# A change to a kernel

A Trainium2 kernel in Tile. Each change is traced through the code before it is run; then its result is given, and at the end why.

## The inputs

From the reference program:

~~~python
D_MODEL = 2048
BATCH = 1
SEQ = 256
DEPTH = 1
N_BRANCH = 4
BRANCH_W = 1024
POOL_W = BRANCH_W
POOL_WINDOWS = (2, 4, 8, 16)
POOL_GROUPS = len(POOL_WINDOWS)
POOL_GW = POOL_W // POOL_GROUPS
SGU_W = BRANCH_W
SGU_HEADS = 8
SGU_HD = SGU_W // SGU_HEADS
CHUNK = 128
N_Q_HEADS = 16
N_KV_HEADS = 2
Q_PER_KV = N_Q_HEADS // N_KV_HEADS
HEAD_DIM = 64
ATTN_W = N_Q_HEADS * HEAD_DIM
KV_W = N_KV_HEADS * HEAD_DIM
WINDOW = 128
BLOCK = 128
NUM_BUCKETS = 32
MAX_DISTANCE = 128
CONV_W = BRANCH_W
CONV_K = 31
ALPHA = (2 * DEPTH) ** 0.25
BETA = (8 * DEPTH) ** -0.25
LN_EPS = 1e-5
IN_SPLITS = (POOL_W, POOL_W,
             SGU_W, SGU_W, SGU_W,
             ATTN_W, KV_W, KV_W, ATTN_W,
             2 * CONV_W, CONV_W,
             N_BRANCH * D_MODEL)
D_IN = sum(IN_SPLITS)
SPLIT_POINTS = [int(p) for p in np.cumsum(IN_SPLITS)[:-1]]
MEM_LEN = 256
EPS = 1e-6
NEG = -1e30
BIG = 1e30
NSA_HEADS = 8
NSA_KV_HEADS = 2
NSA_GROUP = NSA_HEADS // NSA_KV_HEADS
NSA_DK = 128
def setup_inputs(seed=0):
    out = dict(first_inputs(seed))
    for name, value in second_inputs(seed + 1).items():
        if name != "x":
            out[name + "_2"] = value
    return out
def setup_inputs(seed=0):
    import zlib
    import numpy as np
    out = dict(_drawn_inputs(seed))
    spreads = {}
    factors = {'pool_scale': 5.426,
     'sgu_ln_g': 8.0,
     'sgu_ln_b': 8.0,
     'sgu_b': 4.556,
     'attn_sinks': 8.0,
     'rel_bias': 4.983,
     'conv_b': 8.0,
     'conv_ln_g': 6.306,
     'conv_ln_b': 6.868,
     'g_q_2': 3.012,
     'g_kc_2': 7.906,
     'g_ks_2': 5.666,
     'g_kw_2': 5.455,
     'b_gk_2': 3.682,
     'g_gla_out_2': 3.175,
     'g_cross_2': 8.0,
     'g_mem_2': 8.0,
     'g_cq_2': 8.0,
     'g_ck_2': 8.0,
     'g_ffn_2': 8.0}
    for name, (base, spread) in spreads.items():
        noise = np.random.default_rng([zlib.crc32(name.encode()), seed]).standard_normal(out[name].shape)
        drawn = base * np.exp(spread * noise) if base else spread * noise
        out[name] = jnp.asarray(drawn.astype(out[name].dtype))
    for name, factor in factors.items():
        out[name] = (out[name] * factor).astype(out[name].dtype)
    return out
~~~

## The kernel

This version passes the check below. Parts that the changes do not touch are left out, as marked.

~~~python
import math
import itertools
from contextlib import ExitStack
import concourse.bass as bass
import concourse.tile as tile
from concourse import mybir
from concourse.masks import make_identity
from concourse._compat import with_exitstack
F32 = mybir.dt.float32
F32R = mybir.dt.float32r
BF16 = mybir.dt.bfloat16
AF = mybir.ActivationFunctionType
ALU = mybir.AluOpType
AX = mybir.AxisListType
PSUM = bass.MemoryType.PSUM
P = 128
T = 256
D = 2048
W = 1024
DFF = 5632
NFF = DFF // P
CONV_K = 31
ALPHA = 2 ** 0.25
LN_EPS = 1e-5
EPS = 1e-6
NCMP = 15
TM = 552
@with_exitstack
def tile_two_blocks(ctx: ExitStack, tc: tile.TileContext, a: dict, out, parts=(1, 2)):
    nc = tc.nc
    V, S, PE, G = nc.vector, nc.scalar, nc.tensor, nc.gpsimd
    cst = ctx.enter_context(tc.tile_pool(name="cst", bufs=1))
    st = ctx.enter_context(tc.tile_pool(name="st", bufs=3))
    ev = ctx.enter_context(tc.tile_pool(name="ev", bufs=4))
    sm = ctx.enter_context(tc.tile_pool(name="sm", bufs=4))
    pacc = ctx.enter_context(tc.tile_pool(name="pacc", bufs=2, space=PSUM))
    pps = ctx.enter_context(tc.tile_pool(name="pps", bufs=4, space=PSUM))
    ident = cst.tile([P, P], F32, name="ident")
    make_identity(nc, ident)
    ones = cst.tile([P, P], F32, name="ones")
    V.memset(ones, 1.0)
    eps = cst.tile([P, 3], F32, name="eps")
    V.memset(eps[:, 0:1], LN_EPS)
    V.memset(eps[:, 1:2], EPS)
    V.memset(eps[:, 2:3], EPS * P)
    def hi(offset=5000):
        return tc.high_priority(offset=offset)
    chains = []
    def chain(g):
        if next(g, chains) is not chains:
            chains.append(g)
        return g
    def tick():
        for g in list(chains):
            if next(g, chains) is chains:
                chains.remove(g)
    def finish(*gs):
        for g in gs or list(chains):
            for _ in g:
                pass
            if g in chains:
                chains.remove(g)
    def load_half(src, n=1024, cuts=1):
        wf = st.tile([P, 1024], F32, name="wf", bufs=4)
        wh = st.tile([P, 1024], F32R, name="wh")
        wl = st.tile([P, 1024], F32R, name="wl")
        with hi():
            for c in range(cuts):
                sl = slice(c * n // cuts, (c + 1) * n // cuts)
                nc.sync.dma_start(wf[:, sl], src[:, sl])
                S.copy(wh[:, sl], wf[:, sl])
                V.tensor_sub(wl[:, sl], wf[:, sl], wh[:, sl].bitcast(F32))
        return wh, wl
    def load_w(src):
        return [load_half(src[:, 0:1024]), load_half(src[:, 1024:2048])]
    def split(dst, src):
        S.copy(dst[:, :, 0:T], src)
        V.tensor_sub(dst[:, :, T:2 * T], src, dst[:, :, 0:T].bitcast(F32))
    def new_acc():
        return pacc.tile([P, 2, 512], F32, name="acc")
    def ps_tile():
        return pps.tile([P, 512], F32, name="ps")
    def cm_block(acc, e, w, nk, x, k0=0, first=True, last=True):
        wh, wl, o = w
        for k in range(nk):
            lhs = slice(o + k * P, o + (k + 1) * P)
            begin, end = first and k == 0, last and k == nk - 1
            if not end:
                PE.matmul(acc[:, e, :], lhsT=wh[:, lhs], rhs=x(k0 + k), start=begin, stop=False)
                PE.matmul(acc[:, e, 0:T], lhsT=wl[:, lhs], rhs=x(k0 + k)[:, 0:T], start=False, stop=False)
            else:
                PE.matmul(acc[:, e, 0:T], lhsT=wl[:, lhs], rhs=x(k0 + k)[:, 0:T], start=False, stop=False)
                PE.matmul(acc[:, e, :], lhsT=wh[:, lhs], rhs=x(k0 + k), start=begin, stop=True)
    def cm_pair(srcs, x, pre=None):
        acc = new_acc()
        for i in range(2):
            for e, src in enumerate(srcs):
                wh, wl = pre if pre is not None and (i, e) == (0, 0) else load_half(src[:, 1024 * i:1024 * (i + 1)])
                cm_block(acc, e, (wh, wl, 0), 8, x, k0=8 * i, first=i == 0, last=i == 1)
                tick()
        return acc
    def cm_sum(dst, acc, n=2):
        lo = ev.tile([P, 2, T], F32, name="lo", bufs=2)
        with hi():
            S.copy(lo[:, :n, :], acc[:, :n, T:2 * T])
            return V.tensor_add(dst, acc[:, :n, 0:T], lo[:, :n, :])
    def tm_part(acc, src, g0, g1, nk, n, x):
        for g in range(g0, g1):
            wh, wl = load_half(src(g // 2)[:, (g % 2) * 2 * n:(g % 2 + 1) * 2 * n], 2 * n)
            for kk in range(2):
                k = g * 2 + kk
                cols = slice(kk * n, (kk + 1) * n)
                for h in range(2):
                    xh = x(k)[:, h * P:(h + 1) * P]
                    xl = x(k)[:, T + h * P:T + (h + 1) * P]
                    PE.matmul(acc[:, h, :n], lhsT=xh, rhs=wh[:, cols], start=k == 0, stop=False)
                    PE.matmul(acc[:, h, :n], lhsT=xh, rhs=wl[:, cols], start=False, stop=False)
                    PE.matmul(acc[:, h, :n], lhsT=xl, rhs=wh[:, cols], start=False, stop=k == nk - 1)
            tick()
    def tm_chunk(src, nk, n, x):
        acc = new_acc()
        tm_part(acc, src, 0, nk // 2, nk, n, x)
        return acc
    def rsqrt(dst, src, bias, scale):
        S.activation(dst, src, AF.Sqrt, bias=bias, scale=scale)
        V.reciprocal(dst, dst)
    def bc(ap, n):
        return ap.unsqueeze(2).to_broadcast([ap.shape[0], ap.shape[1], n])
    def bc_mid(ap, n):
        return ap.unsqueeze(1).to_broadcast([ap.shape[0], n, ap.shape[1]])
    act = ctx.enter_context(tc.tile_pool(name="act", bufs=2))
    rbp = ctx.enter_context(tc.tile_pool(name="rbp", bufs=1))
    x16 = ctx.enter_context(tc.tile_pool(name="x16", bufs=1))
    mkv = ctx.enter_context(tc.tile_pool(name="mkv", bufs=1))
    yact_ctx = ExitStack()
    ctx.enter_context(yact_ctx)
    yact = yact_ctx.enter_context(tc.tile_pool(name="yact", bufs=2))
    def act_pair(pool, name):
        t = [pool.tile([P, 8, 512], F32R, name=name) for _ in range(2)]
        return t, (lambda k: t[k // 8][:, k % 8, :])
    def row_bc(pool, name, src, n, **kw):
        t = pool.tile([P, n], F32, name=name, **kw)
        nc.sync.dma_start(t, src.partition_broadcast(P))
        return t
    def block1():
        with ExitStack() as c1:
            sd = c1.enter_context(tc.tile_pool(name="sd", bufs=3))
            s8 = c1.enter_context(tc.tile_pool(name="s8", bufs=4))
            def s8t():
                return s8.tile([P, 8, T], F32, name="s8")
            pv = mkv.tile([P, 280], F32, name="cv")
            xt, x = act_pair(act, "xa")
            pre = None
            for q in range(8):
                xs = ev.tile([P, 2, T], F32, name="ev")
# ... lines 156 to 163 left out
            def sec(col, j, pre=None):
                b = col // P + 2 * j
                return cm_pair([a["win"][b], a["win"][b + 1]], x, pre)
            def silu_sec(col, pre=None, after=None):
                g = s8t()
                for j in range(4):
                    acc = sec(col, j, pre if j == 0 else None)
                    sl = slice(2 * j, 2 * j + 2)
                    cm_sum(g[:, sl, :], acc)
                    sg = ev.tile([P, 2, T], F32, name="ev")
                    S.activation(sg, g[:, sl, :], AF.Sigmoid)
                    last = V.tensor_mul(g[:, sl, :], g[:, sl, :], sg)
                    if after is not None:
                        after(last, j)
                return g
            def yt():
                t = yact.tile([P, 8, 512], F32R, name="ya")
                return t, (lambda k: t[:, k, :])
            ga = silu_sec(1024, pre)
            mixt, mixx = yt()
            with tc.tile_pool(name="poolp", bufs=1) as pp:
                inv = row_bc(pp, "inv", a["inv"], 64).rearrange("p (g t) -> p g t", g=4)
                for hf in range(2):
                    ap = pp.tile([P, 4, 272], F32, name="ap", bufs=2)
# ... lines 188 to 191 left out
                    b0 = pp.tile([P, 4, 272], F32, name="b0")
                    b1 = pp.tile([P, 4, 272], F32, name="b1")
# ... lines 194 to 202 left out
                    for o, s in got:
                        gi = 2 * hf + o // 2
                        m = ev.tile([P, 2, T], F32, name="ev")
# ... lines 206 to 210 left out
            lnr = s8.tile([P, 2, W], F32, name="s8")
            nc.sync.dma_start(lnr[:, 0, :], a["sgu_ln_g"].partition_broadcast(P))
            nc.sync.dma_start(lnr[:, 1, :], a["sgu_ln_b"].partition_broadcast(P))
            sw = s8.tile([P, 2, 8, P], F32, name="s8")
# ... lines 215 to 218 left out
            v = s8.tile([P, 2, W], F32, name="s8")
            vv = mkv.tile([P, 2, P], F32, name="ck")
            for n in range(3):
                acc = tm_chunk(lambda g: a["wvv"][n, g], 16, 384, x)
                with hi():
                    if n < 2:
# ... lines 225 to 228 left out
            for h in range(2):
                bs = sm.tile([P, 2, 6], F32, name="bs")
                mv = sm.tile([P, 2], F32, name="mv")
                for i in range(2):
                    V.bn_stats(bs[:, i, :], v[:, h, i * 512:(i + 1) * 512])
                V.bn_aggr(mv, bs)
                rsqrt(mv[:, 1:2], mv[:, 1:2], eps[:, 0:1], 1.0)
                V.tensor_scalar(v[:, h, :], v[:, h, :], mv[:, 0:1], mv[:, 1:2], op0=ALU.subtract, op1=ALU.mult)
                V.tensor_mul(v[:, h, :], v[:, h, :], lnr[:, 0, :])
                V.tensor_add(v[:, h, :], v[:, h, :], lnr[:, 1, :])
            ug = silu_sec(4096)
            yat, ya = yt()
            pw = load_w(a["poolw"])
            for g in range(4):
# ... lines 243 to 246 left out
                t = ev.tile([P, 2, T], F32, name="ev")
# ... lines 248 to 251 left out
            for j in range(4):
                acc = sec(2048, j)
                t = ev.tile([P, 2, T], F32, name="ev")
# ... lines 255 to 257 left out
            for j in range(4):
# ... lines 259 to 265 left out
                sp = ev.tile([P, 2, T], F32, name="ev")
                V.tensor_add(sp.rearrange("p e (n t) -> p e n t", n=2), psv.rearrange("p e (n t) -> p e n t", n=2),
                             sw[:, 1, 2 * j:2 * j + 2, :].unsqueeze(2).to_broadcast([P, 2, 2, P]))
                V.tensor_mul(sp, sp, ug[:, 2 * j:2 * j + 2, :])
                split(ybt[:, 2 * j:2 * j + 2, :], sp)
            c2 = ExitStack()
            c1.enter_context(c2)
            cp = c2.enter_context(tc.tile_pool(name="cp", bufs=1))
            glu = cp.tile([P, 8, 286], F32, name="glu")
            V.memset(glu[:, :, 0:30], 0.0)
            cy = s8t()
            for j in range(4):
                sg = ev.tile([P, 2, T], F32, name="ev")
                cm_sum(sg, sec(8448, j))
                S.activation(sg, sg, AF.Sigmoid)
                t = ev.tile([P, 2, T], F32, name="ev")
                cm_sum(t, sec(7424, j))
                V.tensor_mul(glu[:, 2 * j:2 * j + 2, 30:], t, sg)
            taps = iter([(c, k) for c in range(8) for k in range(CONV_K)])
            def conv(last, n):
                with tc.issue_after(last.ins):
                    for c, k in itertools.islice(taps, n):
                        y, w = cy[:, c, :], cw[:, c, k:k + 1]
                        if k == 0:
                            V.tensor_scalar(y, glu[:, c, 0:T], w, cb[:, c:c + 1], op0=ALU.mult, op1=ALU.add)
                        else:
                            V.scalar_tensor_tensor(y, glu[:, c, k:k + T], w, y, op0=ALU.mult, op1=ALU.add)
            gd = silu_sec(9472, after=lambda last, j: conv(last, 8))
            merged = x16.tile([P, 16, T], F32, name="x16")
            def merge(i, y, first=False, after=None):
                for j in range(8):
                    g = ev.tile([P, 2, T], F32, name="ev")
                    cm_sum(g, sec(10496 + i * D, j))
                    S.activation(g, g, AF.Sigmoid)
                    acc = new_acc()
                    for e, (wh, wl) in enumerate(load_w(a["wbr"][i, j])):
                        cm_block(acc, e, (wh, wl, 0), 8, y)
                    p = ev.tile([P, 2, T], F32, name="ev")
                    cm_sum(p, acc)
                    m = merged[:, 2 * j:2 * j + 2, :]
                    if first:
                        last = V.tensor_mul(m, g, p)
                    else:
                        V.tensor_mul(p, p, g)
                        last = V.tensor_add(m, m, p)
                    if after is not None:
                        after(last, j)
            merge(0, ya, first=True, after=lambda last, j: conv(last, 14))
            ap_ = c2.enter_context(tc.tile_pool(name="ap", bufs=2))
            kT = ev.tile([P, T], F32, name="ev")
            kd = ap_.tile([P, 2, T], F32, name="kd", bufs=1)
            sink = row_bc(ap_, "sink", a["sinks"], 16, bufs=1)
            acc = cm_pair([a["win"][6144 // P]], x)
            cm_sum(kT.unsqueeze(1), acc, n=1)
            V.tensor_copy(kd[0:64, 0, :], kT[0:64, :])
            V.tensor_copy(kd[64:128, 1, :], kT[64:128, :])
            nc.sync.dma_start(kd[64:128, 0, :], kT[0:64, :])
            nc.sync.dma_start(kd[0:64, 1, :], kT[64:128, :])
            qT = s8t()
            for j in range(4):
                conv(cm_sum(qT[:, 2 * j:2 * j + 2, :], sec(5120, j)), 10)
            gc = silu_sec(6400, after=lambda last, j: conv(last, 10))
            yct, yc = yt()
            def weights(b):
                kv = b // 4
                bt = ap_.tile([P, 2, T], F32, name="bt")
                nc.sync.dma_start(bt, a["bias"][:, 2 * b:2 * b + 2, :])
                G.affine_select(out=bt, in_=bt, pattern=[[0, 2], [-1, T]], compare_op=ALU.is_ge, fill=-1e30,
                                base=P, channel_multiplier=1)
                G.affine_select(out=bt, in_=bt, pattern=[[0, 2], [1, T]], compare_op=ALU.is_ge, fill=-1e30,
                                base=-1, channel_multiplier=-1)
                pr = ap_.tile([P, 2, 384], F32, name="pr")
                for hh in range(2):
                    rows = slice(64 * hh, 64 * hh + 64)
                    ps = ps_tile()
                    PE.matmul(ps[:, 0:P], lhsT=qT[rows, b, 0:P], rhs=kd[rows, kv, 0:P], start=True, stop=True)
                    PE.matmul(ps[:, P:384], lhsT=qT[rows, b, P:T], rhs=kd[rows, kv, :], start=True, stop=True)
                    V.scalar_tensor_tensor(pr[:, hh, 0:P], ps[:, 0:P], 0.125, bt[:, hh, P:T], op0=ALU.mult, op1=ALU.add)
                    V.scalar_tensor_tensor(pr[:, hh, P:384], ps[:, P:384], 0.125, bt[:, hh, :], op0=ALU.mult, op1=ALU.add)
                stt = sm.tile([P, 4, 4], F32, name="stt")
                m, l, es = stt[:, 0, :], stt[:, 1, :], stt[:, 2, :]
                m2 = m.rearrange("p (h n) -> p h n", h=2)
                sk = bc(sink[:, 2 * b:2 * b + 2], 2)
                V.tensor_reduce(m2[:, :, 0:1], pr[:, :, 0:P], axis=AX.X, op=ALU.max)
                V.tensor_reduce(m2[:, :, 1:2], pr[:, :, P:384], axis=AX.X, op=ALU.max)
                V.tensor_tensor(m2, m2, sk, op=ALU.max)
                V.tensor_sub(es.rearrange("p (h n) -> p h n", h=2), sk, m2)
                V.tensor_scalar_mul(m, m, -1.0)
                S.activation(es, es, AF.Exp)
                for hh in range(2):
                    for n, sl in enumerate((slice(0, P), slice(P, 384))):
                        i = 2 * hh + n
                        S.activation(pr[:, hh, sl], pr[:, hh, sl], AF.Exp, bias=m[:, i:i + 1], accum_out=l[:, i:i + 1])
                V.tensor_add(l, l, es)
                V.reciprocal(l, l)
                for hh in range(2):
                    for n, sl in enumerate((slice(0, P), slice(P, 384))):
                        i = 2 * hh + n
                        V.tensor_scalar_mul(pr[:, hh, sl], pr[:, hh, sl], l[:, i:i + 1])
                return pr
            def attention():
                prs = {0: weights(0)}
                yield
                for b in range(8):
                    kv = b // 4
                    if b < 7:
                        prs[b + 1] = weights(b + 1)
                    yield
                    yield
                    pr = prs.pop(b)
                    pts = []
                    for hh in range(2):
                        pt = ps_tile()
                        for n in range(3):
                            PE.transpose(pt[:, n * P:(n + 1) * P], pr[:, hh, n * P:(n + 1) * P], ident)
                        pts.append(ap_.tile([P, 384], F32, name="pts"))
                        S.copy(pts[hh], pt[:, :384])
                    yield
                    po = ps_tile()
                    for hh in range(2):
                        o = po[64 * hh:64 * hh + 64, 0:T]
                        PE.matmul(o, lhsT=vv[:, 0, kv * 64:kv * 64 + 64], rhs=pts[hh][:, 0:T], start=True, stop=False)
                        PE.matmul(o[:, P:T], lhsT=vv[:, 1, kv * 64:kv * 64 + 64], rhs=pts[hh][:, T:384], start=False,
                                  stop=True)
                    yo = ap_.tile([P, 1, T], F32, name="yo", bufs=1)
                    V.tensor_mul(yo[:, 0, :], po[:, 0:T], gc[:, b, :])
                    split(yct[:, b:b + 1, :], yo)
                    yield
                    yield
            att = chain(attention())
            merge(1, yb, after=lambda last, j: conv(last, 4))
            finish(att)
            ydt, yd = yt()
            t = sd.tile([P, T], F32, name="sd")
            V.tensor_reduce(t, cy.rearrange("p c t -> p t c"), axis=AX.X, op=ALU.add)
            ps = ps_tile()
            PE.matmul(ps[:, 0:T], lhsT=ones, rhs=t, start=True, stop=True)
            V.scalar_tensor_tensor(cy, bc_mid(ps[:, 0:T], 8), -1.0 / W, cy, op0=ALU.mult, op1=ALU.add)
            ps = ps_tile()
            for j in range(4):
                sq = sd.tile([P, 2, T], F32, name="sd")
                S.activation(sq, cy[:, 2 * j:2 * j + 2, :], AF.Square)
                V.tensor_add(sq[:, 0, :], sq[:, 0, :], sq[:, 1, :])
                PE.matmul(ps[:, 0:T], lhsT=ones, rhs=sq[:, 0, :], start=j == 0, stop=j == 3)
            rs = sd.tile([P, T], F32, name="sd")
            rsqrt(rs, ps[:, 0:T], eps[:, 0:1], 1.0 / W)
            for j in range(4):
                sl = slice(2 * j, 2 * j + 2)
                V.tensor_mul(cy[:, sl, :], cy[:, sl, :], bc_mid(rs, 2))
                for c in (2 * j, 2 * j + 1):
                    V.tensor_scalar(cy[:, c, :], cy[:, c, :], cg[:, c:c + 1], cbb[:, c:c + 1], op0=ALU.mult, op1=ALU.add)
                sg = sd.tile([P, 2, T], F32, name="sd")
                S.activation(sg, cy[:, sl, :], AF.Sigmoid)
                V.tensor_mul(sg, sg, cy[:, sl, :])
                V.tensor_mul(sg, sg, gd[:, sl, :])
                split(ydt[:, sl, :], sg)
            merge(2, yc)
            mt = [yact.tile([P, 8, 512], F32R, name="ya") for _ in range(2)]
            def merged_split(last, j):
                with hi():
                    split(mt[j // 4][:, (2 * j) % 8:(2 * j) % 8 + 2, :], merged[:, 2 * j:2 * j + 2, :])
            merge(3, yd, after=merged_split)
        return lambda k: mt[k // 8][:, k % 8, :]
    def out_proj(x1, wname, nk, y, alpha=None, done=None):
        accs = {}
        ng = nk // 2
        order = [(0, 0, ng // 2), (1, 0, ng // 2), (0, ng // 2, ng), (1, ng // 2, ng), (2, 0, ng), (3, 0, ng)]
        for n, g0, g1 in order:
            if g0 == 0:
                accs[n] = new_acc()
            acc = accs[n]
            tm_part(acc, lambda g: a[wname][n, g], g0, g1, nk, 512, y)
            if g1 < ng:
                continue
            sl = slice(n * 512, (n + 1) * 512)
            with hi():
                if alpha is None:
                    for h in range(2):
                        V.tensor_add(x1[:, h, sl], x1[:, h, sl], acc[:, h, :])
                else:
                    V.scalar_tensor_tensor(x1[:, :, sl], x1[:, :, sl], alpha, acc, op0=ALU.mult, op1=ALU.add)
            if done is not None:
                done(n, sl)
    def late_rms(pool, xin, g, dst):
        ss = sm.tile([P, 2, 4], F32, name="lss", bufs=1)
        rb = rbp.tile([P, T], F32, name="lrb")
        def done(n, sl):
            with hi():
                xg = pool.tile([P, 2, 512], F32, name="lxg", bufs=2)
                V.tensor_mul(xg, xin[:, :, sl], bc_mid(g[:, sl], 2))
                for q in range(2):
                    ps = ps_tile()
                    for e in range(2):
                        for h in range(2):
                            PE.transpose(ps[:, e * T + h * P:e * T + (h + 1) * P],
                                         xg[:, h, (2 * q + e) * P:(2 * q + e + 1) * P], ident)
                    k = 4 * n + 2 * q
                    split(dst[k // 8][:, k % 8:k % 8 + 2, :], ps.rearrange("p (e t) -> p e t", e=2))
                for h in range(2):
                    S.activation(xg[:, h, :], xin[:, h, sl], AF.Square, accum_out=ss[:, h, n:n + 1])
        def fin():
            with hi():
                r = sm.tile([P, 2], F32, name="lr")
                V.tensor_reduce(r, ss, axis=AX.X, op=ALU.add)
                rsqrt(r, r, eps[:, 1:2], 1.0 / D)
                t = ev.tile([P, 2, P], F32, name="ev")
                ps = ps_tile()
                for h in range(2):
                    V.tensor_scalar_mul(t[:, h, :], ones, r[:, h:h + 1])
                    PE.matmul(ps[:, h * P:(h + 1) * P], lhsT=t[:, h, :], rhs=ident, start=True, stop=True)
                V.tensor_copy(rb, ps[:, 0:T])
            return rb
        return done, fin
    def rms_to(xin, gname, dst):
        with tc.tile_pool(name="rn", bufs=2) as rp:
            g = row_bc(rp, "grow", a[gname], D, bufs=1)
            hr = []
            for h in range(2):
                r = rp.tile([P, D], F32, name="hrow")
                ss = sm.tile([P, 1], F32, name="ss")
                S.activation(r, xin[:, h, :], AF.Square, accum_out=ss)
                rsqrt(ss, ss, eps[:, 1:2], 1.0 / D)
                V.scalar_tensor_tensor(r, xin[:, h, :], ss, g, op0=ALU.mult, op1=ALU.mult)
                hr.append(r)
# ... lines 490 to 496 left out
    def chan_rms(xT, g, n):
        for o in range(0, n, 512):
            w = min(512, n - o)
            sq = ev.tile([P, 512], F32, name="ev")
            S.activation(sq[:, :w], xT[:, o:o + w], AF.Square)
            yield
            ps = ps_tile()
            PE.matmul(ps[:, :w], lhsT=ones, rhs=sq[:, :w], start=True, stop=True)
            r = ev.tile([P, 512], F32, name="ev")
            rsqrt(r[:, :w], ps[:, :w], eps[:, 1:2], 1.0 / P)
            V.scalar_tensor_tensor(xT[:, o:o + w], xT[:, o:o + w], g, r[:, :w], op0=ALU.mult, op1=ALU.mult)
    def query_rms(acc, qT, j, g, ss, rb=None):
        t = qT[:, 2 * j:2 * j + 2, :]
        cm_sum(t, acc)
        if rb is not None:
            V.tensor_mul(t, t, bc_mid(rb, 2))
        sq = ev.tile([P, 2, T], F32, name="ev")
        S.activation(sq, t, AF.Square)
        yield
        pq = ps_tile()
        for e in range(2):
            for h in range(2):
                c = 2 * e + h
                PE.matmul(pq[:, c:c + 1], lhsT=sq[:, e, h * P:(h + 1) * P], rhs=ones[:, 0:1], start=True, stop=True)
        V.tensor_copy(ss[:, 4 * j:4 * j + 4], pq[:, 0:4])
        V.tensor_scalar_mul(t, t, g)
    pv2 = cst.tile([P, 6], F32, name="pv2")
    ck = mkv.tile([P, 4, T], F32, name="ck")
    cv = mkv.tile([P, 2, 512], F32, name="cv")
    def memory_norm():
        nc.sync.dma_start(pv2, a["pv2"])
        ht, hx = act_pair(act, "xa")
        with tc.tile_pool(name="mem", bufs=1) as mp:
            mem = mp.tile([P, 2, D], F32, name="mem")
            nc.sync.dma_start(mem, a["mem"])
            rms_to(mem, "g_mem", ht)
        return hx
    def memory_kv(hx):
        for j in range(2):
            acc = cm_pair([a["wck"][2 * j], a["wck"][2 * j + 1]], hx)
            cm_sum(ck[:, 2 * j:2 * j + 2, :], acc)
            chain(chan_rms(ck[:, 2 * j:2 * j + 2, :].rearrange("p h t -> p (h t)"), pv2[:, 5:6], 512))
        acc = tm_chunk(lambda g: a["wcv"][0, g], 16, 512, hx)
        S.copy(cv, acc)
        finish()
    def mixers(x1):
        ht, hx = act_pair(yact, "ya")
        with hi():
            rms_to(x1, "g_mix", ht)
        with ExitStack() as c2:
            t8 = c2.enter_context(tc.tile_pool(name="t8", bufs=1))
            gates = t8.tile([P, 2, 24], F32, name="gates")
            bg = row_bc(t8, "bg", a["b_gate"], 24)
            valid = t8.tile([P, 2], F32, name="valid")
            nc.sync.dma_start(valid, a["valid"])
            kl = t8.tile([P, 4, T], F32, name="kl")
            la = t8.tile([P, 2, 2, 512], F32R, name="la")
            lm = t8.tile([P, 7, P], BF16, name="lm")
            mm = t8.tile([P, 9, P], F32R, name="mm")
            xk = t8.tile([P, 4, P], F32, name="xk")
            dq = t8.tile([P, 8], F32, name="dq")
            ssg = t8.tile([P, 8], F32, name="ssg")
            aT = t8.tile([17, T], F32, name="aT")
            ks = t8.tile([P, 4, T], F32, name="ks")
            vc = t8.tile([NCMP, 2, P], F32, name="vc")
            qT = t8.tile([P, 8, T], F32, name="qT")
            rq = t8.tile([P, 16], F32, name="rq")
            kcT = t8.tile([P, 2 * NCMP], F32, name="kcT")
            dist = t8.tile([P, T], F32, name="dist")
            tm = t8.tile([P, 2, TM], F32, name="tm")
            blh = act.tile([P, 2, 32, 60], F32R, name="xa")
            vr = act.tile([P, 2, 2, W], F32, name="xa")
            vl, rl = vr[:, 0], vr[:, 1]
            vs, vw = tm[:, :, 40:296], tm[:, :, 296:552]
            gv = gates.rearrange("p n (h c) -> p c h n", c=3)
            def sec(b):
                return cm_pair([a["win2"][b], a["win2"][b + 1]], hx)
            for n in range(2):
                acc = tm_chunk(lambda g: a["wtm"][n, g], 16, 276, hx)
                with hi():
                    S.copy(tm[:, :, n * 276:(n + 1) * 276], acc[:, :, :276])
            nc.sync.dma_start(dist, a["dist"])
            for q in range(2):
                t = ev.tile([P, 512], F32, name="ev")
# ... lines 581 to 583 left out
            for q in range(3):
                t = ev.tile([P, 384], F32, name="ev")
# ... lines 586 to 594 left out
            with tc.tile_pool(name="cs", bufs=1) as cs:
                pe = cs.tile([P, 2, 32], F32, name="pe")
                nc.sync.dma_start(pe, a["peT"])
                wc2 = cs.tile([P, 2, 2, P], F32, name="wc2")
                nc.sync.dma_start(wc2, a["wc2"])
                two = cs.tile([60, 30], F32, name="two")
                V.tensor_add(two, ident[0:60, 0:30], ident[0:60, 30:60])
                kc = cs.tile([P, 4, T], F32, name="kc")
                blk = cs.tile([P, 32, 30], F32, name="blk")
                wgk = cs.tile([17, 512], F32, name="wgk")
                nc.sync.dma_start(wgk, a["wgk"])
                for h in range(2):
                    ps = ps_tile()
                    PE.matmul(ps, lhsT=aT[:, h * P:(h + 1) * P], rhs=wgk, start=True, stop=True)
                    t = ev.tile([P, 512], F32, name="ev")
# ... lines 610 to 639 left out
                def compressed(i):
                    hid2 = cs.tile([60, 256], F32, name="hid2")
# ... lines 642 to 644 left out
                    hid = cs.tile([30, 256], F32, name="hid")
                    S.activation(hid, ps[0:30, 0:256], AF.Sigmoid)
                    V.tensor_mul(hid, hid, ps[0:30, 0:256])
                    yield
                    ps = ps_tile()
                    for k in range(2):
                        PE.transpose(ps[:, k * 30:(k + 1) * 30], hid[:, k * P:(k + 1) * P], ident[0:30, 0:30])
                    hT = cs.tile([P, 2, 30], F32, name="hT")
                    V.tensor_copy(hT, ps[:, 0:60].rearrange("p (k n) -> p k n", k=2))
                    yield
                    ps = ps_tile()
                    if i == 0:
                        for k in range(2):
                            PE.matmul(ps[:, 0:30], lhsT=wc2[:, 0, k, :], rhs=hT[:, k, :], start=k == 0, stop=k == 1)
                        V.tensor_copy(kcT, ps[:, 0:30])
                        yield from chan_rms(kcT, pv2[:, 1:2], 30)
                    else:
                        for h in range(2):
# ... lines 663 to 666 left out
                def queries(j):
                    chain(query_rms(sec(2 * j), qT, j, pv2[:, 0:1], rq))
                def keys(j):
                    cm_sum(ks[:, 2 * j:2 * j + 2, :], sec(8 + 2 * j))
                    chain(chan_rms(ks[:, 2 * j:2 * j + 2, :].rearrange("p h t -> p (h t)"), pv2[:, 2 + j:3 + j], 512))
                def compress():
                    for i in range(2):
                        for g in range(8):
                            yield
                            hidden(i, g)
                        yield
                        yield from compressed(i)
                cc = chain(compress())
                for j in range(4):
                    queries(j)
                for j in range(2):
                    keys(j)
                finish()
            nb = c2.enter_context(tc.tile_pool(name="nb", bufs=2))
            mixn = nb.tile([P, 2, 8, P], F32, name="mixn", bufs=1)
            ssn = nb.tile([P, 16], F32, name="ssn", bufs=1)
            cb = nb.tile([P, 16, NCMP], F32, name="cb", bufs=1)
            nc.sync.dma_start(cb, a["cbias"])
            pc = nb.tile([P, 16, NCMP], F32, name="pc", bufs=1)
            rsqrt(rq, rq, eps[:, 2:3], 1.0)
            ps = ps_tile()
            psv = ps[:, 0:16 * NCMP].rearrange("p (c n) -> p c n", c=16)
            for c in range(16):
                kv = c // 8
                PE.matmul(psv[:, c, :], lhsT=qT[:, c // 2, (c % 2) * P:(c % 2 + 1) * P],
                          rhs=kcT[:, kv * NCMP:(kv + 1) * NCMP], start=True, stop=True)
            V.tensor_mul(pc, psv, bc(rq, NCMP))
            V.tensor_add(pc, pc, cb)
            mc = sm.tile([P, 16], F32, name="mc", bufs=1)
# ... lines 701 to 709 left out
            def weights(j, c, bh):
                e, n = c // 2, c % 2
                h, kv, nk = 2 * j + e, j // 2, P * (n + 1)
                ps = ps_tile()
                sv = ps[:, 0:2 * nk].rearrange("p (s k) -> p s k", s=2)
                for s in range(2):
                    PE.matmul(sv[:, s, :], lhsT=qT[:, h, n * P:(n + 1) * P], rhs=ks[:, 2 * s + kv, 0:nk],
                              start=True, stop=True)
                pr = nb.tile([P, 2, T], F32, name="pr")
                V.scalar_tensor_tensor(pr[:, :, 0:nk], sv, rq[:, 4 * j + c:4 * j + c + 1], bc_mid(bh[:, T - nk:T], 2),
                                       op0=ALU.mult, op1=ALU.add)
                stt = sm.tile([P, 2, 2], F32, name="st2")
                m, l = stt[:, 0, :], stt[:, 1, :]
                V.tensor_reduce(m, pr[:, :, 0:nk], axis=AX.X, op=ALU.max, negate=True)
                for s in range(2):
                    S.activation(pr[:, s, 0:nk], pr[:, s, 0:nk], AF.Exp, bias=m[:, s:s + 1], accum_out=l[:, s:s + 1])
                V.reciprocal(l, l)
                V.tensor_mul(l, l, gv[:, 1:3, h, n])
                for s in range(2):
                    V.tensor_scalar_mul(pr[:, s, 0:nk], pr[:, s, 0:nk], l[:, s:s + 1])
                return pr
            def sparse():
                prs = {}
                def begin(c):
                    if c % 2 == 0:
                        bh = prs["bh"] = nb.tile([P, T], F32, name="bh", bufs=1)
                        G.tensor_scalar_mul(bh, dist, 2.0 ** -(c // 2 + 1))
                    prs[c] = weights(c // 4, c % 4, prs["bh"])
                begin(0)
                yield
                for i in range(16):
                    j, c = i // 4, i % 4
                    n, kv = c % 2, j // 2
                    if c == 0:
                        pcT = nb.tile([NCMP, 4, P], F32, name="pcT", bufs=1)
# ... lines 745 to 749 left out
                    if i < 15:
                        begin(i + 1)
                    pr = prs.pop(i)
                    pt = ps_tile()
                    for s in range(2):
# ... lines 755 to 757 left out
                    pts = nb.tile([P, 512], F32, name="pts")
                    S.copy(pts[:, :2 * P * (n + 1)], pt[:, :2 * P * (n + 1)])
                    yield
                    o = po[:, c * P:(c + 1) * P]
                    PE.matmul(o, lhsT=pcT[:, c, :], rhs=vc[:, kv, :], start=True, stop=False)
# ... lines 763 to 767 left out
                    if c == 3:
                        pov = po.rearrange("p (e n d) -> p n e d", e=2, n=2)
                        V.tensor_copy(mixn[:, :, 2 * j:2 * j + 2, :], pov)
                        S.activation(pov, pov, AF.Square)
                        V.tensor_reduce(ssn.rearrange("p (n h) -> p n h", n=2)[:, :, 2 * j:2 * j + 2], pov, axis=AX.X,
                                        op=ALU.add)
                    yield
                rsqrt(ssn, ssn, eps[:, 1:2], 1.0 / P)
                mv_ = mixn.rearrange("p n h d -> p (n h) d")
                V.tensor_mul(mv_, mv_, bc(ssn, P))
                V.tensor_mul(mv_, mv_, bc_mid(gno, 16))
            gno = row_bc(nb, "gno", a["g_nsa_out"], P, bufs=1)
            sp = chain(sparse())
            for j in range(2):
                cm_sum(kl[:, 2 * j:2 * j + 2, :], sec(20 + 2 * j))
            for n in range(2):
                acc = tm_chunk(lambda g: a["wvr"][n, g], 16, 512, hx)
                with hi():
                    S.copy(vl[:, :, n * 512:(n + 1) * 512], acc)
            finish(sp)
            ql = t8.tile([P, 4, T], F32, name="ks")
            for j in range(2):
                t = ql[:, 2 * j:2 * j + 2, :]
                cm_sum(t, sec(16 + 2 * j))
                S.mul(t, t, P ** -0.5)
            gx = act.tile([P, 4096], F32, name="xa")
            og = gx[:, 2048:].rearrange("p (n h d) -> p n h d", n=2, h=4)
            ps = ps_tile()
            for j in range(2):
                t = ev.tile([P, 2, T], F32, name="ev")
                V.tensor_mul(t, ql[:, 2 * j:2 * j + 2, :], kl[:, 2 * j:2 * j + 2, :])
                for e in range(2):
                    for n in range(2):
                        c = (2 * j + e) * 2 + n
                        PE.matmul(ps[:, c:c + 1], lhsT=t[:, e, n * P:(n + 1) * P], rhs=ones[:, 0:1], start=True, stop=True)
            V.tensor_copy(dq, ps[:, 0:8])
            X = gx[:, 0:2048].rearrange("p (l h t) -> p l h t", l=8, h=2)
            def factors(j, n):
                for e in range(2):
                    h = 2 * j + e
                    for q in range(2):
                        ps = ps_tile()
                        for r in range(2):
# ... lines 811 to 813 left out
                        S.activation(X[:, 4 * q:4 * q + 4, e, :], ps.rearrange("p (l t) -> p l t", l=4), AF.Exp)
                qh = ql[:, 2 * j:2 * j + 2, n * P:(n + 1) * P]
                kh = kl[:, 2 * j:2 * j + 2, n * P:(n + 1) * P]
                if n == 0:
# ... lines 818 to 826 left out
            def levels(j, n):
                ats = []
                for e in range(2):
                    h = 2 * j + e
                    at = nb.tile([P, 2, P], F32, name="at")
# ... lines 832 to 846 left out
            def outputs(j, n, ats):
                for e, at in enumerate(ats):
# ... lines 849 to 857 left out
                    jk = ev.tile([P, 512], F32, name="ev")
                    S.activation(jk[:, 0:256], og[:, n, h, :], AF.Square, accum_out=ssg[:, 4 * n + h:4 * n + h + 1])
            def linear():
                factors(0, 0)
                yield
                for i in range(4):
                    yield
                    ats = levels(i // 2, i % 2)
                    if i < 3:
                        factors((i + 1) // 2, (i + 1) % 2)
                    yield
                    outputs(i // 2, i % 2, ats)
                    yield
                rsqrt(ssg, ssg, eps[:, 1:2], 1.0 / 256)
                ov = og.rearrange("p n h d -> p (n h) d")
                V.tensor_mul(ov, ov, bc(ssg, 256))
                V.tensor_mul(ov, ov, bc_mid(ggo, 8))
            ggo = nb.tile([P, 512], F32, name="pts")[:, 0:256]
            nc.sync.dma_start(ggo, a["g_gla_out"].partition_broadcast(P))
            chain(linear())
            def to_hl(dst, src):
                for j in range(4):
                    with hi():
                        ps = ps_tile()
                        for e in range(2):
                            for n in range(2):
                                PE.transpose(ps[:, e * T + n * P:e * T + (n + 1) * P], src(n, 2 * j + e), ident)
                        split(dst[:, 2 * j:2 * j + 2, :], ps.rearrange("p (e t) -> p e t", e=2))
            accs = [new_acc(), new_acc()]
            for g in range(2):
                for n in range(2):
                    tm_part(accs[n], lambda q: a["wvr"][2 + n, q], 4 * g, 4 * g + 4, 16, 512, hx)
            finish()
            mt, mx = act_pair(yact, "ya")
            to_hl(mt[0], lambda n, h: mixn[:, n, h, :])
            of = og.rearrange("p n h d -> p n (h d)")
            for n in range(2):
                with hi():
                    S.copy(rl[:, :, n * 512:(n + 1) * 512], accs[n])
                    for h in range(2):
                        sl = slice(n * 512, (n + 1) * 512)
                        sg = ev.tile([P, 512], F32, name="ev")
                        S.activation(sg, rl[:, h, sl], AF.Sigmoid)
                        V.tensor_mul(of[:, h, sl], of[:, h, sl], rl[:, h, sl])
                        V.tensor_mul(of[:, h, sl], of[:, h, sl], sg)
            to_hl(mt[1], lambda n, h: of[:, n, h * P:(h + 1) * P])
        return mx
    def cross(x1, ynsa):
        xt, xx = act_pair(act, "xa")
        cr_ctx = ExitStack()
        yact_ctx.enter_context(cr_ctx)
        cr = cr_ctx.enter_context(tc.tile_pool(name="cr", bufs=2, reuse_waits="tile"))
        g = row_bc(cr, "grow", a["g_cross"], D, bufs=1)
        done, fin = late_rms(cr, x1, g, xt)
        out_proj(x1, "wout2", 16, ynsa, done=done)
        rb = fin()
        cq = cr.tile([P, 4, T], F32, name="cq", bufs=1)
        rq = cr.tile([P, 8], F32, name="rcq", bufs=1)
        ot = cr.tile([P, 4, 512], F32R, name="ot", bufs=1)
        prs = {}
        def scores(h):
            ps = ps_tile()
            sv = ps.rearrange("p (n m) -> p n m", n=2)
            for n in range(2):
                PE.matmul(sv[:, n, :], lhsT=cq[:, h, n * P:(n + 1) * P], rhs=ck[:, h, :], start=True, stop=True)
            stt = sm.tile([P, 2, 2], F32, name="st2")
            m, l = stt[:, 0, :], stt[:, 1, :]
            V.tensor_reduce(m, sv, axis=AX.X, op=ALU.max, negate=True)
            V.tensor_mul(m, m, rq[:, 2 * h:2 * h + 2])
            prs[h] = pr = cr.tile([P, 2, T], F32, name="cpr")
            for n in range(2):
                S.activation(pr[:, n, :], sv[:, n, :], AF.Exp, bias=m[:, n:n + 1], scale=rq[:, 2 * h + n:2 * h + n + 1],
                             accum_out=l[:, n:n + 1])
            V.reciprocal(l, l)
            for n in range(2):
                V.tensor_scalar_mul(pr[:, n, :], pr[:, n, :], l[:, n:n + 1])
        def values(h):
            pr = prs[h]
            pt = ps_tile()
            for n in range(2):
                for k in range(2):
                    PE.transpose(pt[:, k * T + n * P:k * T + (n + 1) * P], pr[:, n, k * P:(k + 1) * P], ident)
            pts = cr.tile([P, 2, T], F32, name="cpts")
            S.copy(pts, pt.rearrange("p (k t) -> p k t", k=2))
            po = ps_tile()
            for k in range(2):
                PE.matmul(po[:, 0:T], lhsT=cv[:, k, h * P:(h + 1) * P], rhs=pts[:, k, :], start=k == 0, stop=k == 1)
            split(ot[:, h:h + 1, :], po[:, 0:T].unsqueeze(1))
        for j in range(2):
            finish(chain(query_rms(cm_pair([a["wcq"][2 * j], a["wcq"][2 * j + 1]], xx), cq, j, pv2[:, 4:5], rq, rb)))
            rsqrt(rq[:, 4 * j:4 * j + 4], rq[:, 4 * j:4 * j + 4], eps[:, 2:3], 1.0)
            scores(2 * j)
            if j == 1:
                values(1)
            scores(2 * j + 1)
            values(2 * j)
        values(3)
        ht, hx = act_pair(act, "xa")
        g = row_bc(cr, "grow", a["g_ffn"], D, bufs=1)
        done, fin = late_rms(cr, x1, g, ht)
        out_proj(x1, "wco", 4, lambda k: ot[:, k, :], done=done)
        return hx, fin()
    def ffn(x1, hx, rb):
        with tc.tile_pool(name="ffp", bufs=1, reuse_waits="tile") as fp:
            ff = fp.tile([P, NFF, 512], F32R, name="ff")
            rb2 = bc_mid(rb, 2)
            for j in range(NFF // 2):
                g = ev.tile([P, 2, T], F32, name="ev")
                cm_sum(g, cm_pair([a["wgu"][2 * j], a["wgu"][2 * j + 1]], hx))
                V.tensor_mul(g, g, rb2)
                S.activation(g, g, AF.Silu)
                u = ev.tile([P, 2, T], F32, name="ev")
                cm_sum(u, cm_pair([a["wgu"][NFF + 2 * j], a["wgu"][NFF + 2 * j + 1]], hx))
                V.tensor_mul(u, u, rb2)
                V.tensor_mul(u, u, g)
                split(ff[:, 2 * j:2 * j + 2, :], u)
            def store(n, sl):
                for h, q in enumerate((nc.sync, nc.scalar)):
                    q.dma_start(out[h * P:(h + 1) * P, sl], x1[:, h, sl])
            out_proj(x1, "wdown", NFF, lambda k: ff[:, k, :],
                     done=store)
    if 1 in parts:
        y = block1()
        hm = memory_norm() if 2 in parts else None
        x1 = x16.tile([P, 2, D], F32, name="x16")
        nc.sync.dma_start(x1, a["x"])
        bs = sm.tile([P, 2, 4, 6], F32, name="bs8", bufs=1)
        def stats(n, sl):
            with hi():
                for h in range(2):
                    V.bn_stats(bs[:, h, n, :], x1[:, h, sl])
        with tc.tile_pool(name="lnp", bufs=1) as lp:
# ... lines 990 to 994 left out
            with hi():
                for h in range(2):
                    mv = sm.tile([P, 2], F32, name="mv")
                    V.bn_aggr(mv, bs[:, h])
                    rsqrt(mv[:, 1:2], mv[:, 1:2], eps[:, 0:1], 1.0)
                    V.tensor_scalar(x1[:, h, :], x1[:, h, :], mv[:, 0:1], mv[:, 1:2], op0=ALU.subtract, op1=ALU.mult)
                    V.tensor_mul(x1[:, h, :], x1[:, h, :], lg)
                    V.tensor_add(x1[:, h, :], x1[:, h, :], lb)
    else:
        x1 = x16.tile([P, 2, D], F32, name="x16")
# ... lines 1005 to 1009 left out
    y = mixers(x1)
    hx, rb = cross(x1, y)
    yact_ctx.close()
    ffn(x1, hx, rb)
def _layout(i):
    import numpy as np
# ... lines 1016 to 1018 left out
    def cm(w):
        k, n = w.shape
        return c(w.reshape(k // P, P, n // P, P).transpose(2, 1, 0, 3)).reshape(n // P, P, k)
    def tm(w, n):
        k, m = w.shape
        return c(w.reshape(k // 512, 4, P, m // n, n).transpose(3, 0, 2, 1, 4)).reshape(m // n, k // 512, P, 4 * n)
    def rows(w):
        return c(w.reshape(2, P, -1).transpose(1, 0, 2))
    def chan(w):
        return w.reshape(-1, P).T
# ... lines 1029 to 1059 left out
    for n, m in (("g_mix", "g_mix_2"), ("g_mem", "g_mem_2"), ("g_cross", "g_cross_2"), ("g_ffn", "g_ffn_2"),
                 ("b_gate", "b_nsa_gate_2"), ("g_nsa_out", "g_nsa_out_2"), ("g_gla_out", "g_gla_out_2")):
        o[n] = f[m][0]
    o["pv2"] = c(np.stack([f[n + "_2"][0] for n in ("g_q", "g_kc", "g_ks", "g_kw", "g_cq", "g_ck")], 1))
    o["peT"] = c(np.stack([f["pe_k_2"][0].T, f["pe_v_2"][0].T], 1))
    o["wc1"] = c(np.stack([f["w_ck1_2"][0], f["w_cv1_2"][0]]).reshape(2, 4, 8, P, 256).transpose(0, 1, 3, 2, 4)
# ... lines 1066 to 1068 left out
    o["wout2"] = tm(f["w_out_2"][0], 512)
    o["wcq"], o["wck"], o["wcv"] = cm(f["w_cq_2"][0]), cm(f["w_ck_2"][0]), tm(f["w_cv_2"][0], 512)
    o["wco"] = tm(f["w_co_2"][0], 512)
    o["wgu"] = cm(f["w_gu_2"][0])
# ... lines 1073 to 1096 left out
def kernel(**inputs):
    import numpy as _np
    import concourse.bacc as _bacc
    import concourse.tile as _tile
    from concourse import mybir as _mybir
    from concourse.bass_utils import run_bass_kernel_spmd as _run
    nc = _bacc.Bacc("TRN2", target_bir_lowering=False, num_devices=1)
    arrays, args = {}, {}
    for name, v in _layout(inputs).items():
        arrays[f"in_{name}_dram"] = v = _np.ascontiguousarray(v)
        args[name] = nc.dram_tensor(f"in_{name}_dram", v.shape, _mybir.dt.from_np(v.dtype), kind="ExternalInput").ap()
    out = nc.dram_tensor("out_0_dram", (T, D), F32, kind="ExternalOutput").ap()
# ... lines 1109 to 1113 left out
~~~

## The check

Each version is built for the chip and then run in the instruction-level simulator with its race detector on. The run must end, and the outputs must be finite and agree with the reference within bounds. A version can fail by a data race, a semaphore race, a deadlock, NaN or inf, wrong values, a read of memory that it has not written, or a refusal by the build. The simulator fills memory that was never written with NaN and refuses most reads of bytes that still belong to an earlier tile. Tile gives a tile its slot at its first write; tiles of one tag take their slots in the order in which the code first writes them, while other ready work may be reordered; a deadlock over slots is found when the kernel is built.

## Change 1, to the kernel above

~~~diff
--- before.py
+++ after.py
@@ -324,7 +324,6 @@
             qT = s8t()
             for j in range(4):
                 conv(cm_sum(qT[:, 2 * j:2 * j + 2, :], sec(5120, j)), 10)
-            gc = silu_sec(6400, after=lambda last, j: conv(last, 10))
             yct, yc = yt()
             def weights(b):
                 kv = b // 4
@@ -363,9 +362,13 @@
                         i = 2 * hh + n
                         V.tensor_scalar_mul(pr[:, hh, sl], pr[:, hh, sl], l[:, i:i + 1])
                 return pr
+            prs = {}
+            def gate_part(last, j):
+                conv(last, 10)
+                if j == 2:
+                    prs[0] = weights(0)
+            gc = silu_sec(6400, after=gate_part)
             def attention():
-                prs = {0: weights(0)}
-                yield
                 for b in range(8):
                     kv = b // 4
                     if b < 7:
@@ -392,9 +395,9 @@
                     split(yct[:, b:b + 1, :], yo)
                     yield
                     yield
-            att = chain(attention())
+            chain(attention())
             merge(1, yb, after=lambda last, j: conv(last, 4))
-            finish(att)
+            finish()
             ydt, yd = yt()
             t = sd.tile([P, T], F32, name="sd")
             V.tensor_reduce(t, cy.rearrange("p c t -> p t c"), axis=AX.X, op=ALU.add)
@@ -434,6 +437,8 @@
             if g0 == 0:
                 accs[n] = new_acc()
             acc = accs[n]
+            if g0 > 0:
+                finish()
             tm_part(acc, lambda g: a[wname][n, g], g0, g1, nk, 512, y)
             if g1 < ng:
                 continue
@@ -784,12 +789,12 @@
                 acc = tm_chunk(lambda g: a["wvr"][n, g], 16, 512, hx)
                 with hi():
                     S.copy(vl[:, :, n * 512:(n + 1) * 512], acc)
-            finish(sp)
-            ql = t8.tile([P, 4, T], F32, name="ks")
+            ql = rl[:, 0, :].rearrange("p (h t) -> p h t", h=4)
             for j in range(2):
                 t = ql[:, 2 * j:2 * j + 2, :]
                 cm_sum(t, sec(16 + 2 * j))
                 S.mul(t, t, P ** -0.5)
+            finish(sp)
             gx = act.tile([P, 4096], F32, name="xa")
             og = gx[:, 2048:].rearrange("p (n h d) -> p n h d", n=2, h=4)
             ps = ps_tile()
@@ -943,19 +948,22 @@
             for k in range(2):
                 PE.matmul(po[:, 0:T], lhsT=cv[:, k, h * P:(h + 1) * P], rhs=pts[:, k, :], start=k == 0, stop=k == 1)
             split(ot[:, h:h + 1, :], po[:, 0:T].unsqueeze(1))
+        def heads(j, acc):
+            yield from query_rms(acc, cq, j, pv2[:, 4:5], rq, rb)
+            rsqrt(rq[:, 4 * j:4 * j + 4], rq[:, 4 * j:4 * j + 4], eps[:, 2:3], 1.0)
+            yield
+            scores(2 * j)
+            scores(2 * j + 1)
+            yield
+            values(2 * j)
+            values(2 * j + 1)
         for j in range(2):
-            finish(chain(query_rms(cm_pair([a["wcq"][2 * j], a["wcq"][2 * j + 1]], xx), cq, j, pv2[:, 4:5], rq, rb)))
-            rsqrt(rq[:, 4 * j:4 * j + 4], rq[:, 4 * j:4 * j + 4], eps[:, 2:3], 1.0)
-            scores(2 * j)
-            if j == 1:
-                values(1)
-            scores(2 * j + 1)
-            values(2 * j)
-        values(3)
+            chain(heads(j, cm_pair([a["wcq"][2 * j], a["wcq"][2 * j + 1]], xx)))
         ht, hx = act_pair(act, "xa")
         g = row_bc(cr, "grow", a["g_ffn"], D, bufs=1)
         done, fin = late_rms(cr, x1, g, ht)
         out_proj(x1, "wco", 4, lambda k: ot[:, k, :], done=done)
+        finish()
         return hx, fin()
     def ffn(x1, hx, rb):
         with tc.tile_pool(name="ffp", bufs=1, reuse_waits="tile") as fp:
~~~

### Trace

1. The diff in order.
 - `gc = silu_sec(6400, ...)` moves below `weights` (tag `s8`), with `yct` allocated above it as before.
 - `gate_part` runs `conv(last, 10)` and, at j == 2, `prs[0] = weights(0)` (tags `bt`, `pr`, `stt`, `ps`). `attention` loses its own `prs` and first yield.
 - `finish(att)` becomes `finish()`.
 - `out_proj` calls `finish()` before each part with `g0 > 0`.
 - `ql` moves from tag `ks` of `t8` into `rl[:, 0, :]`, inside tile `vr` (tag `xa`). `finish(sp)` moves after the `ql` loop.
 - `cross` gets generator `heads`, chained for j = 0 and 1, and a last `finish()`. Tags: `cpr`, `cpts`, `st2`, `ps`, `ev`, `lo`, and tiles `cq`, `rcq`, `ot`.

2. Names in the early `weights(0)`. It reads `qT`, `kd`, `sink`, `a["bias"]`. The `qT` loop has ended, and the two DMAs into `kd` are traced before it. It does not name `gc`. `attention` reads `gc[:, b, :]`, but its body starts at `chain(attention())`, after the assignment. `prs` is never rebound inside `attention`, only indexed, so the closure is legal. Each name has its writer.

3. Does the early call upset slots? The `s8` order is ga, lnr, sw, v, ug, gd, cy, qT, gc. With four slots, gc is ninth and follows ug, whose last printed reader is the `V.tensor_mul(sp, sp, ug...)` loop. cy, gd, qT and gc fill the four, as before. `weights` takes nothing from `s8` or `ev`. `pr` has 2 slots: `weights(0)` takes the first, `weights(1)` the second at the first `next`. `weights(2)` comes at b = 1, after the b = 0 transposes of `prs.pop(0)` are traced. At b = 6, `weights(7)` reuses the slot of b = 5, already transposed. No cycle.

4. PSUM for that call: at j == 2 the accumulator has been read by `cm_sum`, and `weights` takes one `ps` bank per head half. `pacc` holds 2 x 2 banks and `pps` 4, eight in all. Inside one `ps` bank the two groups are each closed by `stop=True` before the next opens, so a bit clear by the second start harms no open sum.

5. Do the convolution taps still all run before `cy` is reduced? 8x4 + 14x8 + 10x4 + 10x4 + 4x8 = 256, against 8 x 31 = 248. `islice` stops at 248. The count is unchanged.

6. Attention progress. Five yields per b, 40 in all; `chain` uses the first. `merge(1, yb)` gives 4 ticks per j, 32 in total, so the generator is unfinished afterwards. `finish()` drains it before `merge(2, yc)` reads `yct`. Tag `ya`: yct follows yat's slot, ydt follows ybt's; yct's first write at b = 0 precedes ydt's.

7. `finish()` in `out_proj`. Can it run while a generator is executing? `out_proj` is called from plain functions, not from a chained generator, so no re-entry occurs. For `wout2`, `mixers` ended with no chain left after its `finish()`; for `wdown`, `cross` drained everything. The block 1 call is in left-out lines; with no chain open the call does nothing, and with one open it only traces work earlier.

8. `ql` shape: `vr` is [P, 2, 2, 1024], `rl = vr[:, 1]` is [P, 2, 1024], and `rl[:, 0, :]` is 1024 fp32, split as h=4, t=256. That matches the old [P, 4, 256]. `vl` is `vr[:, 0]`, disjoint bytes. Both `cm_sum(t, ...)` calls write all four heads before `V.tensor_mul(t, ql..., kl...)` reads them. SBUF fp32 operands stay legal.

9. Is `ql` overwritten while still needed? `S.copy(rl[:, :, n * 512:(n + 1) * 512], accs[n])` covers these bytes for h = 0. It is traced after the `finish()` that drains `linear()`, so every `ql` read in `factors` is earlier in the trace, and Tile orders the overwrite behind those reads, `hi()` included. Could that new wait close a cycle? `accs` holds both `pacc` slots until the copies; printed `linear` code takes only `ps_tile`, `nb` and `ev` tiles. `factors`, `levels` and `outputs` are partly left out and are not guessed at. The following multiply by `of` needs `linear` complete anyway.

10. The `xa` slots: blh, vr, gx. vr's first printed write is the `vl` copy, ahead of `ql`. gx takes blh's slot, and blh's users in `hidden` ended at the `finish()` in the `cs` block. Nothing waits on vr's slot before `ql` is dead.

11. Moving `finish(sp)`: the old place protected tag `ks`, since sparse reads `ks[:, 2 * s + kv, 0:nk]`. `ql` no longer takes that slot, so the protection is not needed. The `ql` loop ticks sparse 8 more times while using only `acc`, `lo` and `st` tiles. If the generator ends inside a tick, `finish(sp)` loops zero times and `if g in chains` skips the removal. `ggo`, which reuses tag `pts`, is still traced after `finish(sp)`.

12. `heads(0)` by hand. `chain` runs `cm_sum` and Square at once, so the accumulator is read before the j = 1 `cm_pair` calls `new_acc`. That pair ticks four times. Tick 1 does the square sums, `V.tensor_scalar_mul(t, t, g)` and `rsqrt`. Tick 2 runs `scores(0)`, `scores(1)`. Tick 3 runs `values(0)`, `values(1)` and ends. So `ot[:, 0]` and `ot[:, 1]` are written.

13. `heads(1)` inside `out_proj` with nk = 4, ng = 2. Order: (0,0,1), (1,0,1), (0,1,2), (1,1,2), (2,0,2), (3,0,2). Part (0,0,1) reads k = 0, 1, written; its tick does rq. Part (1,0,1) reads k = 0, 1; its tick runs `scores(2)`, `scores(3)`. At (0,1,2) the new `finish()` runs `values(2)`, `values(3)`, and then k = 2, 3 are read. Without that line `ot[:, 2]` would be read unwritten; the `if g0 > 0: finish()` closes it. Both `pacc` slots are held meanwhile, and `heads` asks for none.

14. Buffers in `cross`. `cpr` has 2 slots: 0 and 1 are consumed by `values` before `scores(2)`, and likewise for 2 and 3. In `scores`, `ps` ends with its own Exp reads, in `values` `pt` and `po` are short-lived, so four banks suffice. `lrb` has one slot: the second is first written in `fin()`, while `heads(1)` read the old `rb` at its chain call. `ht` takes the slots of `xt`, last read by the j = 1 pair, and its first write is in `done(0)`, after the drain. `grow` is reloaded after its users in the first `out_proj`.

15. Weighing. No fault follows from the printed lines. The riskiest access is the read of `ot[:, 2:4]` in `out_proj`, closed by the `finish()` at `g0 > 0`; second is `ql` under `rl`, closed by the drain before the `rl` copies. The arithmetic is unchanged. Forecast: the check is expected to pass.

Verdict before the run: it passes the check (chance of passing: 90 in 100).

### Result

The version passed the check.

## Why change 1 passed

A near version read memory that it had not written, or went out of bounds:

~~~text
RuntimeError: Attempt to read data for sbuf tensor ot_14727 (id: 2184) accessed memory that's potentially conflicting with
  - ks_10802 (line 563, id: 1597)
~~~

From that version to this one:

~~~diff
--- before.py
+++ after.py
@@ -438,4 +438,6 @@
                 accs[n] = new_acc()
             acc = accs[n]
+            if g0 > 0:
+                finish()
             tm_part(acc, lambda g: a[wname][n, g], g0, g1, nk, 512, y)
             if g1 < ng:
~~~

The weakest place is `cross`. `chain(heads(j, ...))` now leaves the j = 1 heads unfinished when `out_proj(x1, "wco", 4, lambda k: ot[:, k, :], done=done)` starts. With nk = 4, ng is 2, so parts (0,0,1) and (1,0,1) read only `ot[:, 0]` and `ot[:, 1]`. `heads(0)` wrote both during the ticks of the j = 1 `cm_pair`. The two ticks of those parts bring `heads(1)` through `rsqrt` and then `scores(2)`, `scores(3)`. Part (0,1,2) reads k = 2 and 3. The lines `if g0 > 0:` / `finish()` trace `values(2)` and `values(3)` before it, so Tile sees the writes of `ot` ahead of the reads.

The near version differs only in lacking those two lines. There the matmuls of part (0,1,2) are traced first, because `tick()` comes after them within `tm_part`. The read of `ot` then finds bytes of an older tile: the message names `ot_14727` against `ks_10802`. The likely pair is those matmuls' read of `ot[:, 2]` or `ot[:, 3]` and the old `ks` data of pool `t8`. The deciding rule comes from the code's trace order and the check's stated refusal of bytes that belong to an earlier tile.

On a chip. No chip run of this version is shown, and a pass in the simulator leaves that open.

The trace in hindsight. The forecast was right. Step 13 decided it: it ran `heads(1)` against the six parts of `out_proj` and named the line whose absence the near run shows to be fatal. Recounted: 256 taps offered against 248, 40 yields, 33 of them reached before `finish()`, 8 extra ticks for sparse, three ticks to end `heads(0)`. One remark in step 1 is false: `yct` was not allocated above `gc` before. The old code has `gc = silu_sec(6400, ...)` above `yct, yc = yt()`, and the change reverses the two. This is harmless, since `yct` gets its slot at its first write, which still comes at b = 0 in `attention`. Step 9 left `factors`, `levels` and `outputs` unguessed, and step 7 left the block 1 call of `out_proj`; both rested partly on left-out lines. The pass settles the doubts over a slot cycle with both `pacc` slots held, when the kernel is built, and, in the simulator, over `ql` inside `rl`. The near message names only `ot` and `ks`.

To carry over. When work that writes a tile is turned into a chained generator, count its yields against the ticks before each later read of that tile, noting that `tick()` comes after the reads in `tm_part`. For each part of the tile, find the `tick()` or `finish()` that traces its last write before the first read of that part.
